# A change to a kernel

A Trainium2 kernel in raw Bass. Each change is traced through the code before it is run; then its result is given, and at the end why.

## The inputs

From the reference program:

~~~python
D_MODEL = 1024
BATCH = 1
SEQ = 512
DEPTH = 1
D_MIX = D_MODEL
GDN_HEADS = 4
GDN_DK = 128
GDN_DV = 128
GDN_QK = GDN_HEADS * GDN_DK
GDN_V = GDN_HEADS * GDN_DV
GDN_CONV = 4
GDN_CHUNK = 64
CF_CH = D_MIX - GDN_V
CF_KERNEL = 31
N_EXPERTS = 32
TOP_K = 4
D_FF = D_MODEL
SWIGLU_LIMIT = 7.0
SWIGLU_ALPHA = 1.702
MOE_BLOCK = 128
NORM_EPS = 1e-6
OFF_Q = 0
OFF_K = OFF_Q + GDN_QK
OFF_V = OFF_K + GDN_QK
OFF_Z = OFF_V + GDN_V
OFF_B = OFF_Z + GDN_V
OFF_A = OFF_B + GDN_HEADS
OFF_CF = OFF_A + GDN_HEADS
IN_COLS = OFF_CF + 2 * CF_CH
kernel_name = "hybrid_gdn_conformer_moe_block"
_drawn_inputs = setup_inputs
def setup_inputs(seed: int = 0) -> dict:
    key = jax.random.key(seed)
    ks = jax.random.split(key, 20)
    f32 = jnp.float32
    nrm = lambda k, shape, sc: jax.random.normal(k, shape, f32) * sc
    return {
        "x": jax.random.normal(ks[0], (BATCH, SEQ, D_MODEL), f32),
        "attn_norm_w": 1.0 + nrm(ks[1], (DEPTH, D_MODEL), 0.02),
        "w_in": nrm(ks[2], (DEPTH, D_MODEL, IN_COLS), D_MODEL ** -0.5),
        "gdn_conv_w": nrm(ks[3], (DEPTH, GDN_CONV, 2 * GDN_QK + GDN_V), GDN_CONV ** -0.5),
        "gdn_a_log": jnp.log(jax.random.uniform(ks[4], (DEPTH, GDN_HEADS), f32, 1.0, 16.0)),
        "gdn_dt_bias": nrm(ks[5], (DEPTH, GDN_HEADS), 0.1),
        "gdn_norm_w": 1.0 + nrm(ks[6], (DEPTH, GDN_DV), 0.02),
        "cf_dw_w": nrm(ks[7], (DEPTH, CF_KERNEL, CF_CH), CF_KERNEL ** -0.5),
        "cf_dw_b": nrm(ks[8], (DEPTH, CF_CH), 0.02),
        "cf_ln_w": 1.0 + nrm(ks[9], (DEPTH, CF_CH), 0.02),
        "cf_ln_b": nrm(ks[10], (DEPTH, CF_CH), 0.02),
        "w_out": nrm(ks[11], (DEPTH, D_MIX, D_MODEL), D_MIX ** -0.5),
        "ffn_norm_w": 1.0 + nrm(ks[12], (DEPTH, D_MODEL), 0.02),
        "w_router": nrm(ks[13], (DEPTH, D_MODEL, N_EXPERTS), D_MODEL ** -0.5),
        "b_router": nrm(ks[14], (DEPTH, N_EXPERTS), 0.01),
        "w_gate_up": nrm(ks[15], (DEPTH, N_EXPERTS, D_MODEL, 2 * D_FF), D_MODEL ** -0.5),
        "b_gate_up": nrm(ks[16], (DEPTH, N_EXPERTS, 2 * D_FF), 0.02),
        "w_down": nrm(ks[17], (DEPTH, N_EXPERTS, D_FF, D_MODEL), D_FF ** -0.5),
        "b_down": nrm(ks[18], (DEPTH, N_EXPERTS, D_MODEL), 0.02),
        "final_norm_w": 1.0 + nrm(ks[19], (D_MODEL,), 0.02),
    }
def setup_inputs(seed=0):
    import zlib
    import numpy as np
    out = dict(_drawn_inputs(seed))
    spreads = {}
    factors = {'gdn_dt_bias': 4.383, 'b_gate_up': 5.714, 'b_down': 6.606, 'final_norm_w': 2.831}
    for name, (base, spread) in spreads.items():
        noise = np.random.default_rng([zlib.crc32(name.encode()), seed]).standard_normal(out[name].shape)
        drawn = base * np.exp(spread * noise) if base else spread * noise
        out[name] = __import__('jax').numpy.asarray(drawn.astype(out[name].dtype))
    for name, factor in factors.items():
        out[name] = (out[name] * factor).astype(out[name].dtype)
    return out
~~~

## The kernel

This version passes the check below. Parts that the changes do not touch are left out, as marked.

~~~python
from contextlib import ExitStack
import concourse.bass as bass
from concourse import mybir
F32 = mybir.dt.float32
I32 = mybir.dt.int32
BF16 = mybir.dt.bfloat16
ALU = mybir.AluOpType
ACT = mybir.ActivationFunctionType
AX_X = mybir.AxisListType.X
P = 128
CHUNK = 64
TOP_K = 4
# ... lines 13 to 15 left out
GROUP = 32
GROUPS = 4
CAP = GROUP * GROUPS
STAGES = 4
def block_kernel(nc, x, attn_norm_w, w_in, gdn_conv_w, gdn_a_log, gdn_dt_bias, gdn_norm_w, cf_dw_w, cf_dw_b,
                 cf_ln_w, cf_ln_b, w_out, ffn_norm_w, w_router, b_router, w_gate_up, b_gate_up, w_down,
                 b_down, final_norm_w, out):
    _, SEQ, D = x.shape
    H = gdn_a_log.shape[1]
    DK = gdn_norm_w.shape[1]
    QK = H * DK
    CF = cf_dw_w.shape[2]
    TAPS = cf_dw_w.shape[1]
    CONV = gdn_conv_w.shape[1]
    E = w_router.shape[2]
    T = SEQ // P
    KC = D // P
    CT = CF // P
# ... lines 34 to 36 left out
    PAD = TAPS - 1
# ... lines 38 to 40 left out
    SLOT = 2 * D
# ... lines 42 to 50 left out
    with ExitStack() as ctx:
        def sb(name, cols, dt=F32):
            return ctx.enter_context(nc.sbuf_tensor(name, [P, cols], dt))
        def sem(name):
            return ctx.enter_context(nc.semaphore(name))
        ring = sb("ring", 8 * SLOT)
        dslots = sb("dslots", 4 * SLOT)
# ... lines 58 to 60 left out
        qkbuf = sb("qkbuf", 2 * 2 * SEQ)
        vbuf = sb("vbuf", SEQ)
        intra = sb("intra", H * SEQ)
# ... lines 64 to 68 left out
        consts = sb("consts", 17 * P)
# ... lines 70 to 79 left out
        def view(t, start, *dims):
            n = 1
            for d in dims:
                n *= d
            v = t[:, start:start + n]
            names = "abcd"[:len(dims)]
            if len(dims) > 1:
                v = v.rearrange(f"p ({' '.join(names)}) -> p {' '.join(names)}",
                                **{names[i]: dims[i] for i in range(1, len(dims))})
            return v
# ... lines 90 to 96 left out
        ubuf = view(dslots, 0, CT, SEQ + PAD)
        o0 = CT * (SEQ + PAD)
        cacc = view(dslots, o0, CT, SEQ)
# ... lines 100 to 107 stand in the diff
        lmasksc = view(dslots, o0 + 2 * CHUNK, 5, CHUNK)
        assert o0 + 9 * CHUNK <= 4 * SLOT
        xn = view(convbuf, 0, 2, D)
        thbuf = convbuf[:, 2 * (SEQ + CONV - 1):]
        o0 = 2 * D
# ... lines 113 to 120 left out
        zr = view(zrows, 0, T, QK)
# ... lines 122 to 125 left out
        (ident, ones, triu, blk, half0, half1, strict, trif) = (consts[:, i * P:(i + 1) * P] for i in range(8))
# ... lines 127 to 129 left out
        epst = consts[:, 14 * P:14 * P + 1]
        zero1 = consts[:, 14 * P + 1:14 * P + 2]
        one1 = consts[:, 14 * P + 2:14 * P + 3]
        iota_e = consts[:, 14 * P + 32:14 * P + 64]
        thr = consts[:, 14 * P + 64:14 * P + 64 + ROUNDS_MAX - 1]
# ... lines 135 to 140 stand in the diff
            for d in dims:
# ... lines 142 to 145 left out
        PT = take(CT, 52)
# ... lines 147 to 165 left out
        Gm = view(kbg, 0, T, E)
# ... lines 167 to 170 left out
        S = view(sqbuf, 0, H, P)
        vn = view(sqbuf, SEQ, H, P)
# ... lines 173 to 184 stand in the diff
        xT = view(wq, CAP * 8, GROUPS, KC * GROUP)
# ... lines 186 to 198 left out
        bank = [ctx.enter_context(nc.psum_tensor(f"bank{i}", [P, 512], F32)) for i in range(8)]
# ... lines 200 to 206 left out
        param_in, gate_in, bias_in, late_in, wr_in = (sem(n) for n in
# ... lines 208 to 213 left out
        act_self, dve_self, pool_self = sem("act_self"), sem("dve_self"), sem("pool_self")
# ... lines 215 to 221 left out
        cnt_read = sem("cnt_read")
        ab_dve, ab_act, ga_ready, fold_ready = sem("ab_dve"), sem("ab_act"), sem("ga_ready"), sem("fold_ready")
        proj_done, proj_act, proj_dve = (sem(n) for n in ("proj_done", "proj_act", "proj_dve"))
# ... lines 225 to 230 left out
        a_ready, in_ready, kv_ready, qd_ready = (sem(n) for n in ("a_ready", "in_ready", "kv_ready", "qd_ready"))
        p_done, p_ready, xx_done, xx_ready = (sem(n) for n in ("p_done", "p_ready", "xx_done", "xx_ready"))
        uw_done, uw_ready = sem("uw_done"), sem("uw_ready")
        cacc_ready, mean_done, xc_ready, csq_ready, var_done, crs_ready, cy_ready, cth_ready, cmix_ready = (
            sem(n) for n in ("cacc_ready", "mean_done", "xc_ready", "csq_ready", "var_done", "crs_ready",
                             "cy_ready", "cth_ready", "cmix_ready"))
        ws_done, vn_ready, su_done, s_ready, o_done, o_copied = (sem(n) for n in (
            "ws_done", "vn_ready", "su_done", "s_ready", "o_done", "o_copied"))
        osq_ready, oss_ready, ors_ready, mix_ready, mix_turned, mixT_ready = (sem(n) for n in (
# ... lines 240 to 245 left out
        gm_ready, tg_ready, xnT_half = sem("gm_ready"), sem("tg_ready"), sem("xnT_half")
        gt_done, gt_copied, bd_done, acc_ready = (sem(n) for n in ("gt_done", "gt_copied", "bd_done", "acc_ready"))
        hot_ready, idx_done, idx_ready, gathered, xt_ready = (sem(n) for n in (
            "hot_ready", "idx_done", "idx_ready", "gathered", "xt_ready"))
        gu_used, hid_ready, g2_ready, sg_ready, act_ready = (sem(n) for n in (
            "gu_used", "hid_ready", "g2_ready", "sg_ready", "act_ready"))
        d_used, y_ready, scattered, y_last = sem("d_used"), sem("y_ready"), sem("scattered"), sem("y_last")
        d_last = sem("d_last")
        g2_last, sg_last, act_last = sem("g2_last"), sem("sg_last"), sem("act_last")
# ... lines 255 to 260 stand in the diff
            def mark(self, ins):
                ins.then_inc(self.s, 1)
                self.n += 1
            def settle(self):
                self.eng.wait_ge(self.s, self.n)
# ... lines 266 to 270 left out
        Z0 = Q0 + 3 * H
# ... lines 272 to 292 left out
        def unit_ap(u):
            return view(ring, (u % 8) * SLOT, KC, 256) if u < NU - 2 else view(ring, (u % 8) * SLOT, 4, 512)
        def tokens_left(engine, i):
            return engine.value_load(left[0:1, bass.ds(i, 1)], min_val=0, max_val=SEQ)
# ... lines 297 to 305 stand in the diff
            sp.dma_start(xr[:, 0, :], x2d[0:P, :]).then_inc(x_in[0], 16)
            for i, v in enumerate((cf_dw_b, cf_ln_w, cf_ln_b)):
                sp.dma_start(prow[TAPS + i:TAPS + i + 1, :], v).then_inc(param_in, 16)
# ... lines 309 to 328 left out
            def gate_up(i, c):
                sp.dma_start(view(ring, c * SLOT, SLOT), rows_of(i % E, c)).then_inc(slot_in[c], 16)
# ... lines 331 to 395 left out
        def _(pool):
# ... lines 397 to 472 left out
            for s in range(Q0, NT + 1):
                h, steps = gdn_of(s)
                if 0 in steps:
                    mask_decays(h)
# ... lines 477 to 486 stand in the diff
                    pool.wait_ge(oss_ready, t)
                nc.gpsimd.tensor_tensor(osq, osb[t % 2], osb[t % 2], ALU.mult).then_inc(osq_ready, 1)
# ... lines 489 to 586 left out
            tokens = tokens_left(pool, m + 1)
# ... lines 588 to 602 left out
        def _(act):
            own = Own(act, act_self)
            A = nc.scalar.activation
            act.preload_act_table_set("natural_log_exp_and_others")
            act.dma_start(prow[0:TAPS, :], cf_dw_w[0]).then_inc(param_in, 16)
# ... lines 608 to 613 stand in the diff
                own.mark(A(zrows[:, (t % 2) * D:(t % 2) * D + D], xr[:, t, :], ACT.Square,
# ... lines 615 to 618 left out
                A(rstdx[:, t:t + 1], rstdx[:, t:t + 1], ACT.Exp, scale=-0.5).then_inc(rstdx_ready, 1)
            act.dma_start(bgu_rows, b_gate_up[0]).then_inc(bias_in, 16)
# ... lines 621 to 696 left out
            def gdn(h, k):
# ... lines 698 to 706 left out
                if k == 3:
# ... lines 708 to 714 left out
                    ins.then_inc(kv_ready, 1)
                if k == GDN_STEPS - 1:
                    act.wait_ge(uw_done, h + 1)
                    A(uval[:, h, :, :], view(bank[3], 0, T, P), ACT.Copy).then_inc(uw_ready, 1)
# ... lines 719 to 724 stand in the diff
                    gdn(h, 0)
# ... lines 726 to 728 left out
                if s >= 2:
# ... lines 730 to 750 stand in the diff
                act.wait_ge(o_done, n + 1)
                if t >= 2:
                    act.wait_ge(mix_turned, t - 1)
                A(osb[t % 2][b:b + CHUNK, :, :], view(bank[3 + n % 2], 0, H, P)[ob:ob + CHUNK, :, :],
                  ACT.Copy).then_inc(o_copied, 1)
            def o_rstd(t):
                act.wait_ge(oss_ready, t + 1)
                if t >= 1:
                    act.wait_ge(mix_ready, t)
                own.mark(A(rsl, rso, ACT.Ln, bias=epst, scale=1.0 / DK))
                own.settle()
                A(rsl, rsl, ACT.Exp, scale=-0.5).then_inc(ors_ready, 1)
            def mixT_copy(t):
# ... lines 764 to 770 stand in the diff
                own.settle()
            def x2_rstd(t):
                own.mark(A(rstd2[:, t:t + 1], ss2[:, t:t + 1], ACT.Ln, bias=epst, scale=1.0 / D))
                own.settle()
                A(rstd2[:, t:t + 1], rstd2[:, t:t + 1], ACT.Exp, scale=-0.5).then_inc(rstd2_ready, 1)
# ... lines 776 to 783 left out
            def lgT_copy(t):
# ... lines 785 to 787 left out
                A(lgT, bank[5][:, 0:P], ACT.Copy).then_inc(lgT_copied, 1)
            def top_exp(t):
                act.wait_ge(mx_ready, t + 1)
                A(lgd, lgd, ACT.Exp).then_inc(ex_ready, 1)
                A(e4, e4, ACT.Exp, accum_out=sums[:, 0:1]).then_inc(ex_ready, 1)
# ... lines 793 to 814 stand in the diff
            x2_rstd(0)
            xnT_copy(0)
# ... lines 817 to 830 left out
            xnT_copy(3)
# ... lines 832 to 839 stand in the diff
                gates = slot_gate.rearrange("p s g -> p (s g)")
                for g in range(GROUPS):
                    ins = A(yb[:, g, :], bank[4 + g // 2][:, (g % 2) * QD:(g % 2 + 1) * QD], ACT.Copy,
                            scale=gates[:, bass.ds(stage * GROUPS + g, 1)])
                ins.then_inc(y_ready, 1)
            def sigmoid_gate(visit):
                act.wait_ge(g2_ready, visit)
                A(sg, g2, ACT.Sigmoid, scale=ALPHA).then_inc(sg_ready, 1)
            act.sem_inc(y_ready, 1)
            sigmoid_gate(1)
            with act.Fori(1, m + 1) as i:
                sigmoid_gate(i + 1)
# ... lines 852 to 857 stand in the diff
            for g in range(GROUPS):
                act.wait_ge(g2_last, g + 1)
                A(sg[:, g, :], g2[:, g, :], ACT.Sigmoid, scale=ALPHA).then_inc(sg_last, 1)
            for g in range(GROUPS):
                act.wait_ge(d_last, g + 1)
                A(y_end[:, g, :], bank[g][:, 0:QD], ACT.Copy,
                  scale=slot_gate[:, (E - 1) % STAGES, g:g + 1]).then_inc(y_last, 1)
            act.dma_start(finw, final_norm_w.rearrange("(o d) -> o d", o=1).to_broadcast([P, D])).then_inc(
# ... lines 866 to 877 left out
        def _(dve):
# ... lines 879 to 930 left out
            def taps(n, j_max):
                for _ in range(n):
                    j, k = divmod(tap_at[0], TAPS)
                    if j > j_max or j >= CT:
                        return
                    if k == 0:
                        dve.wait_ge(proj_dve, j + 1)
                        own.mark(V.tensor_scalar(cacc[:, j, :], ubuf[:, j, 0:SEQ], PT[:, j, 0:1],
                                                 PT[:, j, TAPS:TAPS + 1], ALU.mult, ALU.add))
                    else:
                        own.settle()
                        own.mark(V.scalar_tensor_tensor(out=cacc[:, j, :], in0=ubuf[:, j, k:k + SEQ],
                                                        scalar=PT[:, j, k:k + 1], in1=cacc[:, j, :],
                                                        op0=ALU.mult, op1=ALU.add))
                    tap_at[0] += 1
                    if k == TAPS - 1:
                        own.settle()
                        dve.sem_inc(cacc_ready, 1)
# ... lines 949 to 977 left out
            def norm(s):
                kind, h, b = TILES[s]
                if kind != "qkv" or b == 2:
                    return
                dst = (qT[h % 2], kT[h % 2])[b]
                dve.wait_ge(rs_ready, 2 * h + b + 1)
                V.scalar_tensor_tensor(out=dst, in0=dst, scalar=0.5 * (DK ** -0.5 if b == 0 else 1.0),
                                       in1=sq[b], op0=ALU.mult, op1=ALU.mult).then_inc(norm_ready, 1)
# ... lines 986 to 995 left out
            def gdn(h, k):
# ... lines 997 to 1019 left out
                if k == 2:
# ... lines 1021 to 1030 left out
                    V.scalar_tensor_tensor(out=X, in0=X, scalar=-1.0, in1=bcm(identc), op0=ALU.mult,
                                           op1=ALU.add).then_inc(xx_ready, 1)
                    dve.wait_ge(xx_ready, XX_STEPS * h + 1)
                    V.transpose(XT[:, :, :], X[:, :, :]).then_inc(xx_ready, 1)
                if 5 <= k < 15:
                    s = LEVELS[1 + (k - 5) // 2]
                    if k % 2 == 1:
# ... lines 1038 to 1044 stand in the diff
                h, steps = gdn_of(s)
# ... lines 1046 to 1048 left out
                jobs = []
                tap = lambda n: (lambda: taps(n, CT - 1 if s >= Q0 else (s - 2) // 2))
                if p >= 0:
                    jobs += [tap(2) if p >= Z0 else lambda: conv4(p), lambda: None, lambda: silu(p)]
# ... lines 1053 to 1126 stand in the diff
                pair = PAIRS[t % 2]
# ... lines 1128 to 1166 left out
            def gates_of(t):
                dve.wait_ge(ex_ready, 2 * t + 2)
                own.mark(V.reciprocal(sums[:, 1:2], sums[:, 0:1]))
                own.settle()
# ... lines 1171 to 1194 stand in the diff
            tgv = view(tg, 0, T * E, 6)
# ... lines 1196 to 1292 left out
            def add_bias(t):
                dve.wait_ge(bd_done, t + 1)
                V.tensor_tensor(x2[:, t, 0:HALF], BIAS_PAIR[0][:, :], x2[:, t, 0:HALF], ALU.add)
                V.tensor_tensor(x2[:, t, HALF:D], BIAS_PAIR[1][:, :], x2[:, t, HALF:D], ALU.add
                                ).then_inc(acc_ready, 1)
            dve.wait_ge(first_in, 32)
# ... lines 1299 to 1314 stand in the diff
            dve.sem_inc(hid_ready, GROUPS)
# ... lines 1316 to 1327 left out
            def act_part(e, visit, base):
# ... lines 1329 to 1331 left out
                def biased(out, half):
                    bias = bgu[:, half * KC:(half + 1) * KC, bass.ds(e, 1)]
                    bias = bias.rearrange("p b o -> p (b o)").rearrange("p (b o) -> p b o", o=1)
# ... lines 1335 to 1371 left out
            def last_act():
# ... lines 1373 to 1385 left out
                def biased(out, g, half):
                    bias = bgu[:, half * KC:(half + 1) * KC, E - 1:E].to_broadcast([P, KC, GROUP])
# ... lines 1388 to 1399 left out
                def product(g):
# ... lines 1401 to 1403 left out
                    V.scalar_tensor_tensor(out=actT[:, g, :], in0=u2[:, g, :], scalar=1.0, in1=g2[:, g, :],
                                           op0=ALU.add, op1=ALU.mult).then_inc(act_last, 1)
                turn_at = {0: turn(0)}
                for g in range(GROUPS):
                    limits(g)
# ... lines 1409 to 1414 stand in the diff
            dve.wait_ge(acc_ready, T)
            for k in range(TOP_K - 1):
                dve.wait_ge(plane_in[k], 16)
                for t in range(T):
                    if k >= 1:
                        dve.wait_ge(added, (k - 1) * T + t + 1)
                    V.tensor_tensor(fin[:, t, :], fin[:, t, :], PLANES[k][:, t, :], ALU.add).then_inc(added, 1)
# ... lines 1422 to 1436 left out
        def _(pe):
# ... lines 1438 to 1467 left out
            def gates(k):
# ... lines 1469 to 1475 left out
                else:
# ... lines 1477 to 1479 left out
                    M(bank[4][:, 64:64 + TH], triu, g, start=True, stop=True)
                    M(bank[4][:, 96:96 + TH], blk, g, start=True, stop=True)
                    M(bank[4][:, 128:128 + TH], half0, g, start=True, stop=True)
# ... lines 1483 to 1489 stand in the diff
                if kind == "cf":
                    pe.wait_ge(proj_dve, a + 1)
                elif kind == "qkv":
                    pe.wait_ge(proj_act, CT + 3 * a + b + 1)
                else:
                    pe.wait_ge(proj_dve, CT + a + 1)
# ... lines 1496 to 1526 left out
            def gdn(h, k):
# ... lines 1528 to 1579 left out
                if k == 15:
                    pe.wait_ge(xx_ready, XX_STEPS * h + XX_STEPS)
                    pe.wait_ge(kv_ready, h + 1)
# ... lines 1583 to 1586 left out
                    for t, f in TF:
                        r = slice(f * CHUNK, (f + 1) * CHUNK)
                        ins = M(bank[4 + 2 * f][:, t * CHUNK:(t + 1) * CHUNK], kbgv[r, t, :], XT[r, t, :],
# ... lines 1590 to 1595 stand in the diff
                for c in range(KC):
# ... lines 1597 to 1599 left out
                    if s == 2 and c == 1:
# ... lines 1601 to 1623 stand in the diff
                    pe.wait_ge(o_copied, n - 1)
                for h in range(H):
                    ins = M(bank[3 + n % 2][:, h * P:(h + 1) * P], wqT[:, h, n, :], S[:, h, :],
                            start=(h == 0), stop=False, skip_group_check=True)
                ins.then_inc(ws_done, 1)
            def su(n):
                t, f = divmod(n, 2)
                b = CHUNK * f
                ob = CHUNK - b
                if n == 0:
                    pe.wait_ge(uw_ready, 3 * H)
                    pe.wait_ge(qd_ready, H)
                    new = uval[:, :, 0, :]
                else:
                    pe.wait_ge(vn_ready, n)
                    new = vn
                for h in range(H):
                    ins = M(bank[5][:, h * P:(h + 1) * P], ktail[b:b + CHUNK, h, t, :], new[b:b + CHUNK, h, :],
                            start=True, stop=True)
                ins.then_inc(su_done, 1)
                for h in range(H):
                    ins = M(bank[3 + n % 2][ob:ob + CHUNK, h * P:(h + 1) * P],
                            intraT[b:b + CHUNK, h, t, :], new[b:b + CHUNK, h, :],
                            start=(n == 0 and h == 0), stop=True, skip_group_check=True)
                ins.then_inc(o_done, 1)
# ... lines 1649 to 1655 left out
            def outp(t, k0, k1):
                pair = PAIRS[t % 2]
                for k in range(k0, k1):
                    kc, half = divmod(k, 2)
                    c = (kc + H) % KC
                    if k == 0 and t >= 2:
                        pe.wait_ge(x2_ready, t - 1)
# ... lines 1663 to 1668 stand in the diff
                        pe.wait_ge(mixT_ready, t + 1)
                    lhs = mixT[t % 2][:, c, :] if c < H else cacc[:, c - H, t * P:(t + 1) * P]
                    w = view(ring, (4 + c // 2) * SLOT, 2, D)[:, c % 2, half * HALF:(half + 1) * HALF]
                    ins = M(pair[half][:, :], lhs, w, start=(kc == 0), stop=(kc == KC - 1))
                if k1 == 16:
                    ins.then_inc(op_done, 1)
# ... lines 1675 to 1699 left out
            def logits_turn(t):
                pe.wait_ge(lgT_copied, t + 1)
                if t == 0:
                    pe.wait_ge(mixT_ready, T)
                else:
# ... lines 1705 to 1735 stand in the diff
            outp(2, 8, 16)
# ... lines 1737 to 1765 left out
            def idx_mm(e, hot_wait):
# ... lines 1767 to 1771 left out
                                start=(t == 0), stop=(t == T - 1))
# ... lines 1773 to 1782 stand in the diff
                    pe.wait_ge(gt_copied, 1)
                if t >= 1:
                    pe.wait_ge(acc_ready, t)
                for half in range(2):
# ... lines 1787 to 1793 stand in the diff
            def gu_mm(c, g, first=False):
                w = view(ring, c * SLOT, 2, D)
# ... lines 1796 to 1802 left out
            def gate_up(i, first=False, pairs=range(0, KC, 2), known=None):
                tokens = tokens_left(pe, i) if known is None else known
                for c0 in pairs:
                    if first and c0 in EARLY:
                        pe.wait_ge(early_in, 32)
                    else:
                        landed_before = 32 if c0 in EARLY else 48
                        pe.wait_ge(slot_in[c0], i * 16 + landed_before)
                        pe.wait_ge(slot_in[c0 + 1], i * 16 + landed_before)
                    by_bank = c0 == 0
                    if by_bank:
                        if not first:
                            pe.wait_ge(hid_ready, i * GROUPS + 1)
                        for c in (c0, c0 + 1):
                            gu_mm(c, 0, first)
                    with pe.If(tokens > 2 * GROUP):
                        if by_bank and first:
                            pe.wait_ge(xt_ready, 2)
                        elif by_bank:
                            pe.wait_ge(hid_ready, i * GROUPS + 2)
                        for c in (c0, c0 + 1):
                            gu_mm(c, 2, first)
                        with pe.If(tokens > 3 * GROUP):
                            if by_bank and not first:
                                pe.wait_ge(hid_ready, i * GROUPS + 3)
                            for c in (c0, c0 + 1):
                                gu_mm(c, 3, first)
                    if by_bank and not first:
                        pe.wait_ge(hid_ready, i * GROUPS + GROUPS)
                    for c in (c0, c0 + 1):
                        for g in (1,) if by_bank else range(2):
                            ins = gu_mm(c, g, first)
                        ins.then_inc(gu_used, 1)
# ... lines 1836 to 1843 stand in the diff
                    if known is None and c0 == 4:
                        pe.wait_ge(idx_ready, i + 2)
                        idx_mm((i + 2) % E, (i + 3) * (T + 1) - 1)
# ... lines 1847 to 1866 left out
                    down_mm(u, 1).then_inc(d_used, 1)
# ... lines 1868 to 1874 stand in the diff
                pe.wait_ge(act_ready, i)
                pe.wait_ge(y_ready, i)
                tokens = tokens_left(pe, i - 1)
# ... lines 1878 to 1888 stand in the diff
                    c = 2 * u + cc
# ... lines 1890 to 1932 left out
~~~

## The check

Each version is built for the chip and then run in the instruction-level simulator with its race detector on. The run must end, and the outputs must be finite and agree with the reference within bounds. A version can fail by a data race, a semaphore race, a deadlock, NaN or inf, wrong values, a read of memory that it has not written, or a refusal by the build. The simulator fills memory that was never written with NaN and refuses most reads of bytes that still belong to an earlier tile. The race detector takes semaphore waits and drains, with what follows from them, as order. Queue order serves between TensorE's matmuls and transposes, except in the row-tile case below; on another engine it does not order a compute instruction's write after an earlier compute instruction's read, whatever the distance. It also counts as data races, when nothing orders them, two engines on one PSUM bank and 32-partition quadrant, reads included; two matmuls from different row tiles of one tiling mode into one bank and quadrant; and two Pool instructions in which different Q7 cores both read or both write the same 16 partitions, the cores being counted from each operand's start partition. A wait on an engine's compute instruction covers its earlier compute instructions. Most reads of SBUF or PSUM bytes last written under another tensor's name are refused, padding included.

## Change 1, to the kernel above

~~~diff
--- before.py
+++ after.py
@@ -100,8 +100,8 @@
         o0 += CT * SEQ
         HS = T * CHUNK
         Am, X, XT, Pm, DT, Dm = (view(dslots, o0 + i * HS, T, CHUNK) for i in range(6))
-        assert o0 + 5 * SEQ + P <= 3 * SLOT + SLOT // 2
-        o0 = 3 * SLOT + SLOT // 2
+        assert o0 + 6 * SEQ <= 4 * SLOT - 9 * CHUNK
+        o0 = 4 * SLOT - 9 * CHUNK
         identc, lmask1c, lmask2c, lmask4c, lmask8c, lmask16c, lmask32c, strictc, triuc = (
             dslots[:, o0 + i * CHUNK:o0 + (i + 1) * CHUNK] for i in range(9))
         lmaskc = {2: lmask2c, 4: lmask4c, 8: lmask8c, 16: lmask16c, 32: lmask32c}
@@ -135,6 +135,8 @@
         past = consts[:, 15 * P + 4:15 * P + 5]
         tokp = consts[:, 15 * P + 5:15 * P + 6]
         rank0 = consts[:, 15 * P + 8:15 * P + 8 + T]
+        normcol = consts[:, 15 * P + 16:15 * P + 17]
+        normhalf = consts[:, 15 * P + 17:15 * P + 18]
         off = [0]
         def take(*dims):
             n = 1
@@ -173,12 +175,12 @@
         osb = [view(dslots, CT * (SEQ + PAD) + CT * SEQ + i * SEQ, H, P) for i in range(2)]
         osq = view(dslots, CT * (SEQ + PAD) + CT * SEQ + 2 * SEQ, H, P)
         mixT = [view(dslots, CT * (SEQ + PAD) + CT * SEQ + (3 + i) * SEQ, H, P) for i in range(2)]
-        normrow = view(dslots, CT * (SEQ + PAD) + CT * SEQ + 5 * SEQ, P)
+        csum = dslots[:, 4 * SLOT - 9 * CHUNK - SEQ:4 * SLOT - 9 * CHUNK - SEQ + SEQ]
         router = take(KC, E)
         assert off[0] <= 2048, off[0]
         lgT = vbuf[:, 0:P]
         GT = vbuf[0:E, :]
-        bdn = intra[0:E, 0:D]
+        bdn = qkbuf[0:E, 0:D]
         ab_sb = thbuf[:, 0:SEQ]
         prow = qkbuf[0:52, 0:CF]
         xg = view(wq, 0, GROUPS, QD)
@@ -255,6 +257,7 @@
         fss_ready, fin_ready, pool_step, landed = (sem(n) for n in ("fss_ready", "fin_ready", "pool_step",
                                                                     "landed"))
         router_ready, rows_known = sem("router_ready"), sem("rows_known")
+        norm_halved, csum_ready = sem("norm_halved"), sem("csum_ready")
         class Own:
             def __init__(self, eng, s):
                 self.eng, self.s, self.n = eng, s, 0
@@ -297,9 +300,11 @@
         def visits_less_two(engine):
             return engine.value_load(n_iter[0:1, 0:1], min_val=E - 2, max_val=E * ROUNDS_MAX - 2)
         def bank_of(s):
-            return bank[s % 3]
+            return bank[s % 3] if s < Z0 else bank[(s - Z0) % 2]
+        MEAN_BANK = bank[2]
+        MEAN_AT, VAR_AT = Z0, Z0 + 1
         PAIRS = [(bank[0], bank[1]), (bank[2], bank[7])]
-        BIAS_PAIR = (bank[4], bank[5])
+        BIAS_PAIR = (bank[6], bank[7])
         block = ctx.enter_context(nc.Block())
         @block.sync
         def _(sp):
@@ -477,10 +482,12 @@
                 i = s - 1 - Q0
                 if 0 <= i < 3 * H and i % 3 < 2:
                     square(*divmod(i, 3))
-            pool.wait_ge(xc_ready, CT)
-            for j in range(CT):
-                nc.gpsimd.tensor_tensor(ubuf[:, j, 0:SEQ], cacc[:, j, :], cacc[:, j, :], ALU.mult).then_inc(
-                    csq_ready, 1)
+                if s == MEAN_AT:
+                    pool.wait_ge(cacc_ready, 2)
+                    own.mark(nc.gpsimd.tensor_tensor(csum, cacc[:, 0, :], cacc[:, 1, :], ALU.add))
+                    own.settle()
+                    pool.wait_ge(cacc_ready, 3)
+                    nc.gpsimd.tensor_tensor(csum, csum, cacc[:, 2, :], ALU.add).then_inc(csum_ready, 1)
             for t in range(T):
                 pool.wait_ge(o_copied, 2 * t + 2)
                 if t >= 1:
@@ -608,6 +615,7 @@
             act.dma_start(wab, win[:, :, OFF_BA:OFF_BA + 2 * H]).then_inc(gate_in, 16)
             act.dma_start(dtb, gdn_dt_bias[0:1, :].to_broadcast([P, H])).then_inc(gate_in, 16)
             act.dma_start(nA, gdn_a_log[0:1, :].to_broadcast([P, H])).then_inc(gate_in, 16)
+            act.dma_start(normcol, gdn_norm_w.rearrange("o p -> p o")).then_inc(late_in, 16)
             act.wait_ge(consts_ready, 1)
             for t in range(T):
                 act.wait_ge(x_in[t], 16)
@@ -719,6 +727,23 @@
                     d = wqT[:, h, :, :].rearrange("p (t f) c -> p t f c", f=2)
                     A(d[:, :, 0, 0:CHUNK], view(bank[4], 0, T, CHUNK), ACT.Copy).then_inc(uw_ready, 1)
                     A(d[:, :, 1, CHUNK:P], view(bank[6], 0, T, CHUNK), ACT.Copy).then_inc(uw_ready, 1)
+            def conf_square():
+                for j in range(CT):
+                    act.wait_ge(xc_ready, j + 1)
+                    A(ubuf[:, j, 0:SEQ], cacc[:, j, :], ACT.Square).then_inc(csq_ready, 1)
+            def conf_rstd():
+                act.wait_ge(var_done, 1)
+                own.mark(A(csum, MEAN_BANK[:, :], ACT.Ln, bias=epst, scale=1.0 / CF))
+                own.settle()
+                A(csum, csum, ACT.Exp, scale=-0.5).then_inc(crs_ready, 1)
+            def conf_affine():
+                for j in range(CT):
+                    act.wait_ge(cy_ready, j + 1)
+                    own.mark(A(cacc[:, j, :], cacc[:, j, :], ACT.Identity, scale=PT[:, j, 32:33],
+                               bias=PT[:, j, 33:34]))
+                for j in range(CT):
+                    act.wait_ge(act_self, own.n - CT + j + 1)
+                    A(ubuf[:, j, 0:SEQ], cacc[:, j, :], ACT.Tanh).then_inc(cth_ready, 1)
             for s in range(NT + 1):
                 h, steps = gdn_of(s)
                 if 0 in steps:
@@ -730,21 +755,18 @@
                     tile_rs(s - 2)
                 if 3 in steps:
                     gdn(h, 3)
+                if s == MEAN_AT + 3:
+                    conf_affine()
                 if GDN_STEPS - 1 in steps:
                     gdn(h, GDN_STEPS - 1)
+                if s == MEAN_AT:
+                    conf_square()
+                if s == VAR_AT:
+                    conf_rstd()
                 if s == 5:
                     act.wait_ge(bias_turned, 1)
                     A(bgu.rearrange("p a b -> p (a b)"), bank[5][:, :], ACT.Copy).then_inc(bias_ready, 1)
-            act.wait_ge(a_ready, H)
-            act.dma_start(normrow, gdn_norm_w[0:1, :].to_broadcast([P, P])).then_inc(late_in, 16)
             act.preload_act_table_set("natural_log_exp_and_others")
-            def conf_rstd():
-                crs = vbuf[:, :]
-                act.wait_ge(var_done, 1)
-                act.wait_ge(kv_ready, H)
-                own.mark(A(crs, bank[0][:, :], ACT.Ln, bias=epst, scale=1.0 / CF))
-                own.settle()
-                A(crs, crs, ACT.Exp, scale=-0.5).then_inc(crs_ready, 1)
             def o_copy(n):
                 t, f = divmod(n, 2)
                 ob, b = (CHUNK, 0) if f == 0 else (0, CHUNK)
@@ -764,7 +786,9 @@
                 act.wait_ge(mix_turned, t + 1)
                 if t >= 2:
                     act.wait_ge(op_done, t - 1)
-                A(mixT[t % 2], view(bank[6], 0, H, P), ACT.Copy).then_inc(mixT_ready, 1)
+                if t == 0:
+                    act.wait_ge(norm_halved, 1)
+                A(mixT[t % 2], view(bank[6], 0, H, P), ACT.Copy, scale=normhalf).then_inc(mixT_ready, 1)
             def x2_square(t):
                 act.wait_ge(x2_ready, t + 1)
                 own.mark(A(zrows[:, 0:D], x2[:, t, :], ACT.Square, accum_out=ss2[:, t:t + 1]))
@@ -793,22 +817,11 @@
             for n in range(2 * T):
                 o_copy(n)
                 if n == 2:
-                    conf_rstd()
                     mixT_copy(0)
-                if n == 3:
-                    for j in range(CT):
-                        act.wait_ge(cy_ready, j + 1)
-                        own.mark(A(cacc[:, j, :], cacc[:, j, :], ACT.Identity, scale=PT[:, j, 32:33],
-                                   bias=PT[:, j, 33:34]))
-                    for j in range(CT):
-                        act.wait_ge(act_self, own.n - CT + j + 1)
-                        A(ubuf[:, j, 0:SEQ], cacc[:, j, :], ACT.Tanh).then_inc(cth_ready, 1)
-                    act.preload_act_table_set("natural_log_exp_and_others")
                 if n == 4:
                     mixT_copy(1)
                 if n % 2 == 1:
                     o_rstd(n // 2)
-            act.dma_start(bdn, b_down[0]).then_inc(bias_in, 16)
             mixT_copy(2)
             act.wait_ge(mix_ready, T)
             x2_square(0)
@@ -832,8 +845,7 @@
             x2_rstd(3)
             lgT_copy(3)
             top_exp(3)
-            act.wait_ge(gt_done, 1)
-            A(GT, bank[7][0:E, :], ACT.Copy).then_inc(gt_copied, 1)
+            act.dma_start(bdn, b_down[0]).then_inc(bias_in, 16)
             act.wait_ge(route_ready, 1)
             m = visits_less_two(act)
             def results(stage):
@@ -852,6 +864,8 @@
                 act.wait_ge(d_used, i * 4 + 4)
                 act.wait_ge(landed, i * 16)
                 results((i - 1) % STAGES)
+            act.wait_ge(gt_done, 1)
+            A(GT, bank[7][0:E, :], ACT.Copy).then_inc(gt_copied, 1)
             act.wait_ge(d_used, m * 4 + 8)
             act.wait_ge(landed, m * 16 + 16)
             results((E - 2) % STAGES)
@@ -1038,7 +1052,25 @@
                         level(h, s)
                     else:
                         level_x(h, s)
+            def conf_center():
+                assert tap_at[0] == CT * TAPS
+                dve.wait_ge(mean_done, 1)
+                for j in range(CT):
+                    V.scalar_tensor_tensor(out=cacc[:, j, :], in0=MEAN_BANK[:, :], scalar=-1.0 / CF,
+                                           in1=cacc[:, j, :], op0=ALU.mult, op1=ALU.add).then_inc(xc_ready, 1)
+            def conf_scale():
+                dve.wait_ge(crs_ready, 1)
+                for j in range(CT):
+                    dve.wait_ge(csq_ready, j + 1)
+                    V.tensor_tensor(cacc[:, j, :], cacc[:, j, :], csum, ALU.mult).then_inc(cy_ready, 1)
+            def conf_silu():
+                for j in range(CT):
+                    dve.wait_ge(cth_ready, j + 1)
+                    V.scalar_tensor_tensor(out=cacc[:, j, :], in0=ubuf[:, j, 0:SEQ], scalar=1.0,
+                                           in1=cacc[:, j, :], op0=ALU.add, op1=ALU.mult).then_inc(cmix_ready, 1)
             dve.wait_ge(masks_ready, 1)
+            dve.wait_ge(late_in, 16)
+            V.tensor_scalar(normhalf, normcol, 0.5, None, ALU.mult).then_inc(norm_halved, 1)
             own.mark(V.tensor_copy(tri16, trif))
             own.mark(V.tensor_copy(ones16, ones))
             for s in range(NT + 1):
@@ -1053,74 +1085,58 @@
                 if s >= 2:
                     if 0 in steps:
                         steps = [0, 1, 2, 3]
-                        jobs = [jobs[0], lambda: None, lambda: None, jobs[2], lambda: norm(s - 2), tap(1)]
+                        jobs = [jobs[0], lambda: None, lambda: None, jobs[2], lambda: norm(s - 2), tap(2)]
                     elif steps:
                         jobs[1] = tap(1)
-                        jobs += [tap(1), tap(1), lambda: norm(s - 2), tap(3)]
+                        jobs += [tap(2), tap(1), lambda: norm(s - 2), tap(3)]
                     else:
-                        jobs += [tap(4), lambda: norm(s - 2), tap(3)]
+                        jobs += [tap(4), lambda: norm(s - 2), tap(5)]
+                if s == MEAN_AT:
+                    jobs += [conf_center]
+                if s == MEAN_AT + 2:
+                    jobs += [conf_scale]
+                if s == MEAN_AT + 4:
+                    jobs += [conf_silu]
                 for n in range(max(len(steps), len(jobs))):
                     if n < len(steps):
                         gdn(h, steps[n])
                     if n < len(jobs):
                         jobs[n]()
-            while tap_at[0] < CT * TAPS:
-                taps(1, CT)
-            def conf_center():
-                dve.wait_ge(mean_done, 1)
-                for j in range(CT):
-                    V.scalar_tensor_tensor(out=cacc[:, j, :], in0=bank[1][:, :], scalar=-1.0 / CF,
-                                           in1=cacc[:, j, :], op0=ALU.mult, op1=ALU.add).then_inc(xc_ready, 1)
             def router_scale():
                 dve.wait_ge(wr_in, 48)
                 for r in range(2):
                     ins = V.tensor_tensor(router[:, CT * r:CT * (r + 1), :], router[:, CT * r:CT * (r + 1), :],
                                           PT[:, :, 48 + r:49 + r].to_broadcast([P, CT, E]), ALU.mult)
                 ins.then_inc(router_ready, 1)
-            def conf_scale():
-                dve.wait_ge(crs_ready, 1)
-                for j in range(CT):
-                    dve.wait_ge(csq_ready, j + 1)
-                    V.tensor_tensor(cacc[:, j, :], cacc[:, j, :], vbuf[:, :], ALU.mult).then_inc(cy_ready, 1)
-            def conf_silu():
-                for j in range(CT):
-                    dve.wait_ge(cth_ready, j + 1)
-                    V.scalar_tensor_tensor(out=cacc[:, j, :], in0=ubuf[:, j, 0:SEQ], scalar=1.0,
-                                           in1=cacc[:, j, :], op0=ALU.add, op1=ALU.mult).then_inc(cmix_ready, 1)
-            def z_weight():
-                dve.wait_ge(late_in, 16)
-                dve.wait_ge(proj_dve, CT + T)
-                for t in range(T):
-                    zt = zr[:, t, :].rearrange("p (h c) -> p h c", h=H)
-                    own.mark(V.scalar_tensor_tensor(
-                        out=zt, in0=zt, scalar=0.5,
-                        in1=normrow.rearrange("p (o c) -> p o c", o=1).to_broadcast([P, H, P]),
-                        op0=ALU.mult, op1=ALU.mult))
-            def rec(n):
+            def first_state():
+                dve.wait_ge(su_done, 1)
+                V.tensor_copy(S, view(bank[5], 0, H, P)).then_inc(s_ready, H)
+            def new_values(n):
                 t, f = divmod(n, 2)
                 b = CHUNK * f
-                if n == 0:
-                    dve.wait_ge(su_done, 1)
-                    V.tensor_copy(S, view(bank[5], 0, H, P)).then_inc(s_ready, H)
-                    return
                 dve.wait_ge(ws_done, n)
                 V.tensor_tensor(vn[b:b + CHUNK, :, :], uval[b:b + CHUNK, :, t, :],
                                 view(bank[3 + n % 2], 0, H, P)[b:b + CHUNK, :, :], ALU.subtract
                                 ).then_inc(vn_ready, 1)
+            def state(n):
+                t, f = divmod(n, 2)
                 dve.wait_ge(su_done, n + 1)
                 for h in range(H):
                     V.scalar_tensor_tensor(out=S[:, h, :], in0=S[:, h, :],
                                            scalar=gtB[:, f, t * H + h:t * H + h + 1],
                                            in1=view(bank[5], 0, H, P)[:, h, :], op0=ALU.mult,
                                            op1=ALU.add).then_inc(s_ready, 1)
-            def gated(t):
+            def out_sums(t):
                 dve.wait_ge(osq_ready, t + 1)
                 V.tensor_reduce(rso, osq, AX_X, ALU.add).then_inc(oss_ready, 1)
+            def out_norm(t):
                 dve.wait_ge(ors_ready, t + 1)
                 o = osb[t % 2]
                 own.mark(V.tensor_tensor(o, o, rsl.rearrange("p (h o) -> p h o", o=1).to_broadcast([P, H, P]),
                                          ALU.mult))
-                own.settle()
+            def out_gate(t):
+                own.settle()
+                o = osb[t % 2]
                 V.tensor_tensor(o, o, zr[:, t, :].rearrange("p (h c) -> p h c", h=H), ALU.mult
                                 ).then_inc(mix_ready, 1)
             def residual(t):
@@ -1171,24 +1187,35 @@
                 dve.wait_ge(gate_ready, t + 1)
                 V.scalar_tensor_tensor(out=Gm[:, t, :], in0=lgd, scalar=sums[:, 1:2], in1=Msk[:, t, :],
                                        op0=ALU.mult, op1=ALU.mult).then_inc(gm_ready, 1)
-            rec(0)
-            conf_center()
-            rec(1)
-            z_weight()
-            rec(2)
-            gated(0)
-            rec(3)
-            conf_scale()
-            rec(4)
-            conf_silu()
-            gated(1)
-            rec(5)
+            first_state()
+            new_values(1)
+            state(1)
+            new_values(2)
+            state(2)
+            new_values(3)
+            out_sums(0)
+            state(3)
+            new_values(4)
+            out_norm(0)
+            state(4)
+            out_gate(0)
+            new_values(5)
+            out_sums(1)
+            state(5)
+            new_values(6)
+            out_norm(1)
+            state(6)
+            out_gate(1)
+            new_values(7)
+            out_sums(2)
+            state(7)
+            out_norm(2)
+            out_gate(2)
             router_scale()
-            rec(6)
-            gated(2)
             residual(0)
-            rec(7)
-            gated(3)
+            out_sums(3)
+            out_norm(3)
+            out_gate(3)
             normed(0)
             residual(1)
             normed(1)
@@ -1299,16 +1326,12 @@
             first_turn(0)
             dve.wait_ge(gathered, 32)
             first_turn(1)
-            add_bias(0)
             dve.wait_ge(idx_done, 2)
             numbers(own.n, 1)
             own.n += STEPS_IDX
             hot(2)
             dve.wait_ge(hot_ready, 3 * T + 2)
             lower(2)
-            add_bias(1)
-            add_bias(2)
-            add_bias(3)
             m = visits_less_two(dve)
             xt_turn(1)
             TURNS = (0, 2, 3, 1)
@@ -1409,6 +1432,8 @@
                     if g + 1 < GROUPS:
                         turn_at[g + 1] = turn(g + 1)
                     product(g)
+            for t in range(T):
+                add_bias(t)
             dve.wait_ge(gu_used, m * KC + 2 * KC)
             dve.wait_ge(d_used, m * 4 + 4)
             last_act()
@@ -1483,7 +1508,10 @@
                     M(bank[4][:, 128 + TH:128 + 2 * TH], half1, g, start=True, stop=True
                       ).then_inc(gsum_done, 1)
             def free_bank(s):
-                p = s - 3
+                if s < Z0:
+                    p = s - 3
+                else:
+                    p = s - 2
                 if p < 0:
                     return
                 kind, a, b = TILES[p]
@@ -1590,6 +1618,17 @@
                                 start=True, stop=True)
                     ins.then_inc(uw_done, 1)
             AT = {0: (1, 3, 5, 7, 8), 5: (2, 4, 5, 7, 8), 10: (1, 2, 4, 5, 7, 8)}
+            def conf_mean():
+                pe.wait_ge(csum_ready, 1)
+                pe.wait_ge(proj_act, CT + 3 * H - 2)
+                M(MEAN_BANK[:, :], ones, csum, start=True, stop=False)
+                pe.wait_ge(cacc_ready, CT)
+                M(MEAN_BANK[:, :], ones, cacc[:, CT - 1, :], start=False, stop=True).then_inc(mean_done, 1)
+            def conf_var():
+                for j in range(CT):
+                    pe.wait_ge(csq_ready, j + 1)
+                    ins = M(MEAN_BANK[:, :], ones, ubuf[:, j, 0:SEQ], start=(j == 0), stop=(j == CT - 1))
+                ins.then_inc(var_done, 1)
             for s in range(NT):
                 h, steps = gdn_of(s)
                 at = AT[steps[0]] if steps else ()
@@ -1601,23 +1640,16 @@
                         gates(1)
                     if s == 4 and c == 1:
                         bias_turn()
+                    if s == MEAN_AT and c == 3:
+                        conf_mean()
+                    if s == VAR_AT and c == 3:
+                        conf_var()
                     if c == 3 and s >= Q0 + 2:
                         if TILES[s - 2][0] == "qkv":
                             ssum(s - 2 - Q0)
                     for n, a in enumerate(at):
                         if a == c + 1:
                             gdn(h, steps[n])
-            def conf_mean():
-                pe.wait_ge(cacc_ready, CT)
-                pe.wait_ge(proj_dve, CT + T)
-                for j in range(CT):
-                    ins = M(bank[1][:, :], ones, cacc[:, j, :], start=(j == 0), stop=(j == CT - 1))
-                ins.then_inc(mean_done, 1)
-            def conf_var():
-                pe.wait_ge(csq_ready, CT)
-                for j in range(CT):
-                    ins = M(bank[0][:, :], ones, ubuf[:, j, 0:SEQ], start=(j == 0), stop=(j == CT - 1))
-                ins.then_inc(var_done, 1)
             def ws(n):
                 pe.wait_ge(s_ready, H * n)
                 if n >= 2:
@@ -1663,6 +1695,7 @@
                     if k == 0 and t == 0:
                         pe.wait_ge(cmix_ready, CT)
                         pe.wait_ge(crs_ready, 1)
+                        pe.wait_ge(proj_dve, CT + T)
                         for i in range(4):
                             pe.wait_ge(slot_in[4 + i], 32)
                     if c == 0 and half == 0:
@@ -1705,31 +1738,38 @@
                     pe.wait_ge(mx_ready, t)
                 TR(bank[6][:, 0:P], lgT, ident).then_inc(lg_done, 1)
             su(0)
-            conf_mean()
+            outp(0, 0, 1)
             ws(1)
+            outp(0, 1, 2)
             su(1)
+            outp(0, 2, 3)
             ws(2)
+            outp(0, 3, 4)
             su(2)
-            conf_var()
+            outp(0, 4, 5)
             ws(3)
+            outp(0, 5, 6)
+            su(3)
+            outp(0, 6, 8)
+            ws(4)
             mix_turn(0)
-            su(3)
-            ws(4)
+            outp(1, 0, 1)
             su(4)
-            outp(0, 0, 4)
+            outp(1, 1, 3)
             ws(5)
-            outp(0, 4, 8)
+            outp(1, 3, 4)
+            su(5)
+            outp(1, 4, 6)
+            ws(6)
+            outp(1, 6, 8)
             mix_turn(1)
-            su(5)
+            su(6)
             outp(0, 8, 12)
-            ws(6)
-            outp(0, 12, 16)
-            su(6)
-            outp(1, 0, 4)
             ws(7)
-            outp(1, 4, 8)
+            outp(0, 12, 14)
+            su(7)
+            outp(0, 14, 16)
             mix_turn(2)
-            su(7)
             outp(1, 8, 16)
             outp(2, 0, 8)
             xn_turn(0)
@@ -1773,10 +1813,11 @@
                 ins.then_inc(idx_done, 1)
             pe.wait_ge(tg_ready, T + 2)
             idx_mm(0, T)
-            pe.wait_ge(cnt_read, 1)
-            for t in range(T):
-                ins = TR(bank[7][0:E, t * P:(t + 1) * P], Gm[:, t, :], ident)
-            ins.then_inc(gt_done, 1)
+            def gates_turn():
+                pe.wait_ge(cnt_read, 1)
+                for t in range(T):
+                    ins = TR(bank[7][0:E, t * P:(t + 1) * P], Gm[:, t, :], ident)
+                ins.then_inc(gt_done, 1)
             def routed_bias(t):
                 if t == 0:
                     pe.wait_ge(bias_in, 32)
@@ -1787,7 +1828,6 @@
                     ins = M(BIAS_PAIR[half][:, :], GT[:, t * P:(t + 1) * P], bdn[:, half * HALF:(half + 1) * HALF],
                             start=True, stop=True)
                 ins.then_inc(bd_done, 1)
-            routed_bias(0)
             pe.wait_ge(route_ready, 1)
             m = visits_less_two(pe)
             pe.sem_inc(d_used, 4)
@@ -1836,8 +1876,6 @@
                     if first and c0 == 0:
                         pe.wait_ge(idx_ready, 1)
                         idx_mm(1, 2 * T + 1)
-                    if first and c0 < 6:
-                        routed_bias(c0 // 2 + 1)
                     if first and c0 == 6:
                         pe.wait_ge(idx_ready, 2)
                         idx_mm(2, 3 * T + 2)
@@ -1868,7 +1906,6 @@
             tokens = tokens_left(pe, 0)
             pe.wait_ge(xt_ready, 1)
             gate_up(0, first=True, known=tokens)
-            pe.wait_ge(acc_ready, T)
             with pe.Fori(1, m + 1) as i:
                 pe.wait_ge(xt_ready, i + 2)
                 gate_up(i)
@@ -1878,11 +1915,19 @@
                 down(i - 1, tokens)
             tokens = tokens_left(pe, m + 1)
             pe.wait_ge(xt_ready, m + 3)
-            gate_up(m + 1, pairs=(0, 2), known=tokens)
+            pe.wait_ge(idx_ready, m + 3)
+            gates_turn()
+            gate_up(m + 1, pairs=(0,), known=tokens)
+            routed_bias(0)
+            gate_up(m + 1, pairs=(2,), known=tokens)
+            routed_bias(1)
             pe.wait_ge(act_ready, m + 1)
             pe.wait_ge(y_ready, m + 1)
             down(m, tokens_left(pe, m))
-            gate_up(m + 1, pairs=(4, 6), known=tokens)
+            routed_bias(2)
+            gate_up(m + 1, pairs=(4,), known=tokens)
+            routed_bias(3)
+            gate_up(m + 1, pairs=(6,), known=tokens)
             def last_down(u, g):
                 w = view(ring, u * SLOT, 2, D)
                 for cc in range(2):
~~~

### Trace

1. Hunks in order.
 - Views: the nine mask blocks move to dslots column 7616. `csum` takes 7104..7616. `normrow` goes, and `normcol`/`normhalf` sit in consts. `bdn` moves from intra to qkbuf.
 - Semaphores `norm_halved` and `csum_ready` are added.
 - Banks: tiles from Z0 on use banks 0 and 1. The conformer mean and variance use bank 2, and BIAS_PAIR becomes banks 6 and 7.
 - Pool: the squares go, and the three-way `csum` sum comes at MEAN_AT.
 - ACT: normcol DMA; `conf_square`, `conf_rstd` and `conf_affine` move into the tile loop; `mixT_copy` scales by `normhalf`; the `bdn` DMA and GT copy come later.
 - DVE: `conf_center`, `conf_scale` and `conf_silu` become jobs at s=20, 22, 24; tap counts change; `z_weight` goes; `rec` and `gated` are split and reordered; `add_bias` moves behind the expert loop.
 - PE: `conf_mean` and `conf_var` move into tiles 20 and 21; the su/ws/outp/mix_turn order changes; `gates_turn` and `routed_bias` move to the end.

2. Space in dslots (8192 columns). `ubuf` is 4·542=2168, `cacc` ends at 4216, and the six T×64 views end at 5752. `osb` is 4216..5240, `osq` ends at 5752, `mixT` ends at 6776. `csum` starts at 7104 and ends at 7616. Masks take 7616..8192. The new assert gives 7288 <= 7616, and the mask assert gives 8192 <= 8192. No printed view overlaps.

3. Are the taps finished when `assert tap_at[0] == CT * TAPS` runs? 124 are needed. Q0=8 and Z0=20, as the tile lists imply. Slots without GDN steps give 9 taps, and a head's three slots give 2+7+7=16. `gdn_of` is left out. With a start at s=12, s=2..11 gives 90 and s=12..19 gives 41, so 131. With a start at s=11 it is 81+48=129. Both pass 124 before s=20, so `pe.wait_ge(cacc_ready, CT)` inside tile 20 does not depend on DVE work of that tile.

4. Pool sum. `pool.wait_ge(cacc_ready, 2)` precedes the first add, `own.settle()` separates the two adds, and the third plane has its own wait. ACT overwrites `csum` only after `var_done`, which covers the earlier mean matmul that read it.

5. Bank rotation. Tile 17 is the last in bank 2; 18 and 19 use banks 0 and 1, then 20→0 and 21→1. `free_bank` now checks s-2, i.e. the same bank's previous user. `conf_mean` waits `proj_act` CT+3H-2=CT+10, which is tile 17 (head 3, b=0: CT+9+0+1). That closes the entry to bank 2.

6. Does `conf_var` overwrite bank 2 while `conf_center` still reads it? Its first matmul (start) follows `pe.wait_ge(csq_ready, 1)`. That increment follows `act.wait_ge(xc_ready, 1)`, i.e. only plane 0 of `conf_center`. DVE reads of `MEAN_BANK` for planes 1 to 3 are not covered by this chain, where the removed code waited `csq_ready, CT` and used another bank. An order could still come from PE GDN steps run earlier in tile 21, if they wait on DVE work issued after `conf_center`; those lines (1528 to 1579) are left out. This stays a possible race.

7. `conf_scale` waits `crs_ready` and `csq_ready`. `conf_affine` at s=23 waits `cy_ready` from s=22. `conf_silu` at s=24 lies within `range(NT + 1)`. The var→rstd→scale→tanh→silu chain always points to an earlier slot of the producing engine, so it does not cycle.

8. Weight of the norm. `normhalf` is [P,1] along the value dimension. After the transpose that dimension is the partition, and 0.5·w matches the removed `z_weight` product. `norm_halved` is awaited in `mixT_copy(0)`.

9. Recurrence order, PE: `su(0), outp, ws(1), ..., su(3), outp(0, 6, 8), ws(4), mix_turn(0), outp(1, 0, 1), su(4)`. Before the change it was `ws(3), mix_turn(0), su(3)`. DVE now: `new_values(4), out_norm(0), state(4), out_gate(0)`. `outp(0, 0, 8)` covers c=4..7 only, so it reads `cacc`, not `mixT`; its `cmix_ready` wait is met at s=24, before `first_state()`.

10. Can `mix_turn(0)` complete? It transposes the gated `osb[0]` into bank 6, from which `mixT_copy` reads. Its body is left out, but the only producer of the finished tile is the multiply that ends `.then_inc(mix_ready, 1)`, now in `out_gate`. The passing code had to order that DVE write before the PE read, so PE needs `mix_ready` at 1 there.

11. When does `mix_ready` reach 1? `out_gate(0)` stands behind `state(4)` in DVE's in-order stream. `state(4)` begins `dve.wait_ge(su_done, n + 1)`, i.e. 5. Each `su` gives one increment: su(0) to su(3) give 4, and the fifth is `su(4)`. PE issues `su(4)` after `mix_turn(0)`. So PE waits for `out_gate(0)`, DVE waits for `su(4)`, and neither advances.

12. Does another path break the cycle? `vn_ready` 4 from `new_values(4)` is already given, but `su(4)` is not reached. No other line increments `su_done` or, in print, `mix_ready`. The old order escaped: `gated(0)` stood before `rec(3)`, and `su(0)` to `su(2)` fed everything ahead of it. The same pattern repeats at `mix_turn(1)` before `su(6)`, with `out_gate(1)` behind `state(6)`, which waits for 7.

13. Tail. `routed_bias(0)` waits `gt_copied`; ACT copies GT after its loop, before the `d_used` m·4+8 wait, so no cycle there. `routed_bias(t)` waits `acc_ready, t` from `add_bias(t-1)`, which DVE runs before its `gu_used` wait. The `idx_ready, m + 3` wait needs DVE to consume m+3 index products; that loop is left out.

14. Weighing. The cycle of steps 10 and 11 is certain on every schedule, given that PE waits for the gated tile it transposes. The bank 2 overlap of step 6 would be met earlier, but hangs on unseen waits. The forecast is that PE and DVE stall at the fifth recurrence step.

Verdict before the run: it deadlocks (chance of passing: 3 in 100).

### Result

The version failed with a data race.

~~~text
PsumBankConflict: PSUM bank conflict (core 0): PE WRITE(bank2) and the earlier DVE READ(bank2) both use PSUM bank 2, partitions 0-31, and nothing orders them: the earlier instruction is DVE instruction #288 and engine PE is only synchronized with DVE instructions through #285.
Prior Instruction I-2025 : DVE TensorScalarPtr out=[dt.float32@dslots_set+3704:[[8192, 128], [1, 512]]] in=[dt.float32@bank2_set:[[512, 128], [1, 512]], -0.001953125, dt.float32@dslots_set+3704:[[8192, 128], [1, 512]]] op0=AluOpType.mult reverse0=False op1=AluOpType.add reverse1=False apply_transpose=False is_tensor_scalar_addr=False is_scalar_tensor_tensor=True is_tensor_tensor_scan=False negate_second_output=False  update:S[xc_ready]++1
Current Instruction I-3700 :  PE Matmult wait:S[csq_ready]>=1 out=[dt.float32@bank2_set:[[512, 128], [1, 512]]] in=[dt.float32@dslots_set:[[8192, 128], [1, 512]], dt.float32@consts_set+128:[[2176, 128], [1, 128]]] start_tensor_calc=True stop_tensor_calc=False tile_size=(128, 128) tile_position=(0, 0) 
~~~

## Trying a fix

Step 6: DVE #288 is `conf_center`'s last bank 2 read; PE's first `conf_var` matmul, waiting `csq_ready` 1, is synchronized only through #285. The first write needs `csq_ready` at `CT`. Steps 10 to 12 name a separate cycle that this stop hid; both `mix_turn` calls move behind their `su`.

~~~diff
--- before.py
+++ after.py
@@ -1626,6 +1626,6 @@
                 M(MEAN_BANK[:, :], ones, cacc[:, CT - 1, :], start=False, stop=True).then_inc(mean_done, 1)
             def conf_var():
+                pe.wait_ge(csq_ready, CT)
                 for j in range(CT):
-                    pe.wait_ge(csq_ready, j + 1)
                     ins = M(MEAN_BANK[:, :], ones, ubuf[:, j, 0:SEQ], start=(j == 0), stop=(j == CT - 1))
                 ins.then_inc(var_done, 1)
@@ -1753,7 +1753,7 @@
             outp(0, 6, 8)
             ws(4)
-            mix_turn(0)
             outp(1, 0, 1)
             su(4)
+            mix_turn(0)
             outp(1, 1, 3)
             ws(5)
@@ -1763,6 +1763,6 @@
             ws(6)
             outp(1, 6, 8)
+            su(6)
             mix_turn(1)
-            su(6)
             outp(0, 8, 12)
             ws(7)
~~~

`csq_ready` 4 follows `xc_ready` 4, so every bank 2 read precedes the first variance write, and no later DVE slot is needed. `su(4)` and `su(6)` now release `state(4)` and `state(6)` before their gates are awaited. Both turns still precede `ws(5)` and `ws(7)`, whose `o_copied` counts need the `mixT_copy` calls. The unseen `mix_turn` body and the moved bias tail, with banks 6 and 7, remain the risks. Chance of passing: 72 in 100.

The patched version passed the check.

The run confirms that the two orders together pass; the patched version was not run on a chip. The wait cures the race but orders more than needed. The first write does not need `csq_ready` at `CT`, as the try says: `xc_ready` at `CT` before it, with the per-plane `csq_ready` waits kept, covers the reads. As patched, the first variance matmul also waits for the squares of planes 1 to 3. "Both `mix_turn` calls" means 0 and 1; `mix_turn(2)` already followed `su(7)`. Those two hunks rest on a guess at the left-out `mix_turn` body, and no run tested them alone.

## Why change 1 failed

The rule, stated by the message, is that a PE write and a DVE read of one bank and quadrant need an order. Before the change the mean was in `bank[1]`, the variance in `bank[0]`, and PE waited `csq_ready, CT`. The change puts both into `bank[2]` and lets the first variance matmul go at `csq_ready` 1, which follows the read for plane 0 only; the reads for planes 1 to 3 are left without an order.

A chip would be exposed too. The Trainium skill's PSUM page says such overlap raises `PSUM_COLLISION` and mostly gives the reader wrong data. Even without overlap in time, planes 1 to 3 could subtract a sum of squares instead of the mean. Neither version was run on a chip, so how often that would happen is not known.

The trace in hindsight. Step 6 found the exact pair, but left it as "a possible race"; step 14 then ranked it below the cycle and forecast a deadlock. The trace allowed that earlier waits of tile 21 might supply an order, and the run showed that they do not. Step 14 itself says that the bank 2 overlap would be met earlier: `conf_var` stands inside the tile loop, before `su(0)`, so the race stopped the program before the recurrence.

Steps 10 to 12 describe a likely second fault. No run shows it: the first run ended before it, and the patched version mended it together with the race. In the patched version `mix_turn(0)` follows `su(4)` and `mix_turn(1)` follows `su(6)`, which removes that cycle whether or not the left-out body waits as step 10 infers.

The bank counts of step 5 recount correctly. Step 2's "No printed view overlaps" is too broad: by its own columns `osb` and `osq` (4216..5752) lie on the six T×64 views, a reuse that the change did not bring in. Step 7's "earlier slot" does not hold from var to rstd, which both stand at s=21. Neither slip bears on the result.

To carry over. When two PSUM results that used separate banks are put into one, check that the first matmul of the second result is ordered after the last read of the first, by a wait of its own or by one that it follows. A count of 1 on a per-plane semaphore chain covers plane 0 alone.
